# A change to a kernel

A Trainium2 kernel in Tile. Each change is traced through the code before it is run; then its result is given, and at the end why.

## The inputs

From the reference program:

~~~python
D_MODEL = 1024
BATCH = 1
SEQ = 256
DEPTH = 1
N_META = 16
EPS = 1e-6
BLOCK = 128
D_RNN = D_MODEL
RG_BLOCKS = 8
RG_BS = D_RNN // RG_BLOCKS
CONV_W = 4
RG_C = 8.0
MLA_HEADS = 16
Q_LORA = 384
KV_LORA = 256
QK_NOPE = 64
QK_ROPE = 32
V_DIM = 64
ROPE_BASE = 10000.0
PEER_HEADS = 8
PEER_NKEYS = 128
PEER_EXPERTS = PEER_NKEYS * PEER_NKEYS
PEER_QDIM = 256
PEER_TOPK = 16
IN_SIZES = (D_RNN, D_RNN, Q_LORA, KV_LORA, QK_ROPE, D_MODEL, D_MODEL)
IN_SPLITS = tuple(int(s) for s in np.cumsum(IN_SIZES)[:-1])
D_IN = int(sum(IN_SIZES))
DEPTH_2 = 2
N_A_LAYERS = DEPTH_2 // 2
N_B_LAYERS = DEPTH_2 - N_A_LAYERS
D_FF = ((8 * D_MODEL // 3) + 127) // 128 * 128
CONV_WIDTH = 31
HEAD_DIM = 128
N_HEADS = D_MODEL // HEAD_DIM
MOBA_BLOCK = 256
MOBA_TOPK = 3
Q_CHUNK = 32
RMS_EPS = 1e-6
LN_EPS = 1e-5
MACARON_WEIGHT = 0.5
NEG_INF = -1e30
_drawn_inputs = setup_inputs
def setup_inputs(seed=0):
    out = dict(first_inputs(seed))
    for name, value in second_inputs(seed + 1).items():
        if name != "x":
            out[name + "_2"] = value
    return out
def setup_inputs(seed=0):
    import zlib
    import numpy as np
    out = dict(_drawn_inputs(seed))
    spreads = {}
    factors = {'norm1_g': 3.36,
     'rg_ba': 8.0,
     'rg_bx': 6.246,
     'q_norm_g': 6.457,
     'kv_norm_g': 6.664,
     'final_g': 4.05,
     'ffn_norm_post_2': 3.606,
     'mix_norm_pre_2': 3.025,
     'mix_norm_post_2': 2.845,
     'conv_ln_b_2': 2.671,
     'kv_norm_2': 4.657,
     'norm2_g': 5.156,
     'conv_b_in_2': 4.89,
     'conv_b_dw_2': 3.556}
    for name, (base, spread) in spreads.items():
        noise = np.random.default_rng([zlib.crc32(name.encode()), seed]).standard_normal(out[name].shape)
        drawn = base * np.exp(spread * noise) if base else spread * noise
        out[name] = __import__('jax').numpy.asarray(drawn.astype(out[name].dtype))
    for name, factor in factors.items():
        out[name] = (out[name] * factor).astype(out[name].dtype)
    return out
~~~

## The kernel

This version passes the check below. Parts that the changes do not touch are left out, as marked.

~~~python
import math
from contextlib import ExitStack
import numpy as np
import concourse.bass as bass
import concourse.tile as tile
from concourse import mybir
F32 = mybir.dt.float32
F32R = mybir.dt.float32r
BF16 = mybir.dt.bfloat16
I32 = mybir.dt.int32
U32 = mybir.dt.uint32
AF = mybir.ActivationFunctionType
ALU = mybir.AluOpType
AX = mybir.AxisListType
PSUM = bass.MemoryType.PSUM
D = 1024
NM = 16
T = 256
TT = NM + T
NFF = 11
NEG = -1e30
EPS = 1e-6
G_NORM1, G_NORM2, G_FINAL, G_FPRE, G_FPOST, G_MPRE, G_MPOST, G_KV, G_BOUT = 0, 1, 2, 3, 7, 11, 13, 15, 16
P_CW, P_CB, P_BA, P_BX, P_LAM, P_BIN, P_DB, P_LG, P_LB, P_DW = 0, 4, 5, 6, 7, 8, 10, 11, 12, 13
# ... lines 25 to 33 stand in the diff
    nc = tc.nc
    with ExitStack() as ctx:
        try:
            _body(nc, tc, ctx, a, out, dbg)
        except Stop:
            pass
def _body(nc, tc, ctx, a, out, dbg):
    def pool(stack, name, bufs=1, space=None):
        cm = tc.tile_pool(name=name, bufs=bufs) if space is None else tc.tile_pool(name=name, bufs=bufs, space=space)
        p = cm.__enter__()
        stack.callback(cm.__exit__, None, None, None)
        return p
    def dump(name, ap):
        if dbg is not None and name in dbg:
            nc.sync.dma_start(dbg[name], ap)
    def stop(name):
        if dbg is not None and dbg.get("stop") == name:
            raise Stop()
    gp = pool(ctx, "glob")
    pp = pool(ctx, "psum", space=PSUM)
    def ps(tag):
        return pp.tile([128, 512], F32, name=tag, tag=tag, bufs={"pm": 2, "pt": 2, "pa": 4}[tag])
    def load_const(name, shape, src, dt=F32):
# ... lines 57 to 63 stand in the diff
    iota = load_const("iota", [128, 128], a["iota"])
    pv = load_const("pv", [128, NPV, 8], a["pv"])
    mhalf = gp.tile([128, 1], F32, name="mhalf")
    nc.vector.memset(mhalf, -0.5)
    small = pool(ctx, "small")
    class Stream:
        def __init__(self):
            self.pools = [(gp, 2, 3)]
            self.reset()
        def reset(self):
# ... lines 74 to 80 stand in the diff
            p, k = self.rseq[self.ri % len(self.rseq)]
            self.ri += 1
            raw = p.tile([128, 2048], F32, name="raw", tag=f"raw{k}", bufs=self.pools[k][1])
            dst = raw[:, :n]
            if len(src.shape) == 3:
                dst = dst.rearrange("p (c w) -> p c w", c=src.shape[1])
            nc.sync.dma_start(dst, src)
# ... lines 88 to 96 stand in the diff
                nc.vector.tensor_tensor(out=lo, in0=r, in1=hi.bitcast(F32), op=ALU.subtract)
                res.append((hi, lo))
            return res
    st = Stream()
    def cut(pair, c):
        return tuple(v.rearrange("p (c w) -> p c w", c=c) for v in pair)
# ... lines 103 to 107 left out
    def split_to(hi, lo, src):
        nc.scalar.activation(hi, src, AF.Copy)
        nc.vector.tensor_tensor(out=lo, in0=src, in1=hi.bitcast(F32), op=ALU.subtract)
    def rstd(parts, n, wk, rows=128, mul=None, eps=EPS):
        k = len(parts)
        ss = small.tile([128, 2], F32, name="ss", tag="ss", bufs=4)
        for i, p in enumerate(parts):
            sq = wk.tile([128, D], BF16, name="sq", tag="sq", bufs=1)
            nc.scalar.activation(sq[:rows, :p.shape[-1]], p, AF.Square, accum_out=ss[:rows, i:i + 1])
        r = small.tile([128, 1], F32, name="rs", tag="rs", bufs=4)
        if k == 2:
            nc.vector.tensor_tensor(out=r[:rows], in0=ss[:rows, 0:1], in1=ss[:rows, 1:2], op=ALU.add)
            src = r
        else:
            src = ss
        nc.vector.tensor_scalar(r[:rows], src[:rows, 0:1], 1.0 / n, eps, ALU.mult, ALU.add)
        r2 = small.tile([128, 1], F32, name="rr", tag="rr", bufs=6)
        nc.gpsimd.tensor_tensor(out=r2[:rows], in0=r[:rows], in1=mhalf[:rows], op=ALU.pow)
        if mul is not None:
            nc.vector.tensor_scalar(r2[:rows], r2[:rows], mul, None, ALU.mult)
        return r2
    def gain(i, wk, n=D, src=None, bufs=2):
        g = wk.tile([128, n], F32, name="gain", tag=f"gain{n}", bufs=bufs)
        s = a["gains"][i] if src is None else src
        nc.sync.dma_start(g, s.partition_broadcast(128))
        return g
    def transposes(src, nblk, dst_fn, rows=128):
        for b in range(0, nblk, 4):
            n = min(4, nblk - b)
            p = ps("pt")
# ... lines 138 to 145 left out
    def norm_T(src, g, hi, lo, off, wk, rows=128):
        r = rstd([src], D, wk, rows)
        xn = wk.tile([128, D], F32, name="xn", tag="xn", bufs=1)
        nc.vector.scalar_tensor_tensor(out=xn[:rows], in0=src, scalar=r[:rows], in1=g[:rows], op0=ALU.mult, op1=ALU.mult)
        transposes(xn, 8, to_pair(hi, lo, off, rows), rows)
    def gemm_i(srcs, rhs, evac, n, off=0, tag="pa"):
        for r, src in enumerate(srcs):
            p = [ps(tag) for _ in range(2)]
            for u, pair in enumerate(st.units(src)):
                wh, wl = cut(pair, 4)
                for cc in range(4):
                    c = u * 4 + cc
                    for ob in range(2):
                        s = slice(ob * 128, ob * 128 + 128)
                        mm3(p[ob][:, :n], (wh[:, cc, s], wl[:, cc, s]),
# ... lines 161 to 167 stand in the diff
        def go(c, pair, t):
            for half in range(2):
                s = slice(half * 512, half * 512 + 512)
# ... lines 171 to 177 stand in the diff
                    late.append((c, pair))
                else:
                    go(c, pair, 1)
        return acc, lambda: [go(c, pair, 1) for c, pair in late]
    def rows_src(w, n):
        v = w.rearrange("(n c p) d -> n p c d", c=2, p=128)
        return [v[i] for i in range(n)]
    def xt_tile():
        return gp.tile([128, 8, 256], F32R, name="xT", tag="xT", bufs=2)
    with ExitStack() as s1:
        bp = pool(s1, "b1")
        def S(shape, dt=F32, name="S"):
            t = bp.tile([128, 2200], dt, name=name, tag="S", bufs=13)
            n = 1
            for v in shape[1:]:
                n *= v
            v = t[:shape[0], :n]
            if len(shape) == 3:
                v = v.rearrange("p (c w) -> p c w", c=shape[1])
            return v
        def tmp(name, shape, bufs=2, dt=F32):
            return bp.tile(shape, dt, name=name, tag=name, bufs=bufs)
# ... lines 200 to 208 left out
        tiles = ((0, NM), (NM, 128), (NM + 128, 128))
# ... lines 210 to 218 left out
        nc.scalar.activation(az, az, AF.Exp, scale=-1.0)
# ... lines 220 to 253 left out
        def rope_rows(dst1, dst2, x1, x2, ri, n, heads):
            cs = rope[ri][:n, 0:16]
            sn = rope[ri][:n, 16:32]
            t1 = tmp("ropet", [128, 3, 256], 1)
# ... lines 258 to 267 left out
            p = {i: ps("pm" if len(tl) == 2 else "pa") for i in tl}
# ... lines 269 to 281 left out
        def ev_ckv(i, p):
# ... lines 283 to 291 left out
            pt = ps("pt")
# ... lines 293 to 310 left out
                p = ps("pa")
# ... lines 312 to 338 left out
        kT = [S([96, 8, TT], F32, f"kT{i}") for i in range(2)]
# ... lines 340 to 342 left out
            p = ps("pa")
# ... lines 344 to 357 left out
        wv = st.units(a["wkv"])
# ... lines 359 to 361 left out
                p = ps("pa")
# ... lines 363 to 371 left out
            pq = [ps("pm") for _ in range(2)]
# ... lines 373 to 381 left out
        qT = [S([96, 8, T], F32, f"qT{i}") for i in range(2)]
        for t in range(2):
            x1, x2 = qr[t][:, :, 64:80], qr[t][:, :, 80:96]
            rope_rows(x1, x2, x1, x2, t + 1, 128, 16)
            for h in range(0, 16, 4):
                pt = ps("pt")
# ... lines 388 to 394 left out
        gg = S([128, 8, T], F32, "gg")
# ... lines 396 to 399 left out
        for _ in rsteps:
# ... lines 401 to 409 left out
        scale = 96.0 ** -0.5
        orow = S([128, 2, D], F32, "orow")
        for h in range(16):
            if h % 2 == 0:
                k = h // 2
                gemm_i([a["win"][8 + k]], n1, ev_raw(sgr if k < 4 else sga, 2 * (k % 4)), T, NM)
            for t in range(2):
                nk = 144 + 128 * t
                nt = t + 1
                sp = ps("pm")
                nc.tensor.matmul(sp[:, :nk], qT[h // 8][:, h % 8, t * 128:(t + 1) * 128], kT[h // 8][:, h % 8, :nk], start=True, stop=True)
                sc = tmp("sc", [128, TT], 3)
                mxv = small.tile([128, 1], F32, name="mxv", tag="mxv", bufs=4)
                ms = mask[:, 0:144] if t == 0 else mask[:, 144:144 + TT]
# ... lines 424 to 430 stand in the diff
                    nc.tensor.transpose(pt[:, j * 128:(j + 1) * 128], sc[:, NM + j * 128:NM + (j + 1) * 128], ident)
                nc.tensor.transpose(pt[:NM, nt * 128:(nt + 1) * 128], sc[:, 0:NM], ident)
                pT = tmp("pT", [128, 3, 128], 2)
                nc.vector.tensor_copy(pT[:, :nt, :], pt[:, :nt * 128].rearrange("p (j t) -> p j t", j=nt))
                nc.scalar.activation(pT[:NM, 2, :], pt[:NM, nt * 128:(nt + 1) * 128], AF.Copy)
                po = ps("pa")
                hs = slice(h * 64, h * 64 + 64)
                for j in range(nt):
                    nc.tensor.matmul(po[:, :64], pT[:, j, :], vA[:, j, hs], start=j == 0, stop=False)
                nc.tensor.matmul(po[:, :64], pT[:NM, 2, :], vM[:, hs], start=False, stop=True)
                nc.vector.tensor_scalar(orow[:, t, hs], po[:, :64], rsum, None, ALU.mult)
# ... lines 442 to 456 stand in the diff
        oT = (S([128, 8, T], F32R, "oTh"), S([128, 8, T], F32R, "oTl"))
        for t in range(2):
            transposes(orow[:, t, :], 8, to_pair(oT[0], oT[1], t * 128, 128))
        mT = (xt_tile(), xt_tile())
        def ev_att(b, p):
            nc.vector.tensor_tensor(out=sga[:, b, :], in0=p, in1=sga[:, b, :], op=ALU.mult)
# ... lines 463 to 497 stand in the diff
        gemm_i([a["wpq"][i] for i in range(8)], xT, ev_q, T)
        for t in range(2):
            for g4 in range(4):
                p = ps("pm")
# ... lines 502 to 528 stand in the diff
                V.match_replace(wk1, Tv[:, h, k, 0:8], src, -3.4e38)
                yield
# ... lines 531 to 537 stand in the diff
                for i0, ni, nj, o in CAND:
                    d = dst[:, :, o:o + ni * nj].rearrange("p h (i j) -> p h i j", i=ni)
                    V.tensor_tensor(out=d, in0=bc(src[:, :, 0, i0:i0 + ni], nj),
                                    in1=src[:, :, 1, 0:nj].unsqueeze(2).to_broadcast([128, 8, ni, nj]), op=ALU.add)
                yield
            for h in range(8):
                c = cand[:, h, :]
                wk1 = wks[h % 2]
                V.max(tsv[:, h, 0:8], c)
                V.max_index(posu[:, h, 0:8], tsv[:, h, 0:8], c)
                V.match_replace(wk1[:, :NCAND], tsv[:, h, 0:8], c, -3.4e38)
# ... lines 549 to 558 stand in the diff
                V.tensor_tensor(out=eq, in0=eq, in1=cidx[:, h, :].unsqueeze(1).to_broadcast([128, 16, NCAND]), op=ALU.mult)
                V.tensor_reduce(fidx[:, h, :], eq, AX.X, ALU.add)
                yield
            f2 = fidx.rearrange("p h k -> p (h k)")
            V.tensor_copy(sli[:, 0], f2)
            V.tensor_scalar(sli[:, 1], sli[:, 0], 127, None, ALU.bitwise_and)
            V.tensor_scalar(sli[:, 0], sli[:, 0], 7, None, ALU.logical_shift_right)
            V.tensor_scalar(sl[:, 0].rearrange("p h k -> p (h k)"), sli[:, 0], -1.0, None, ALU.mult)
            V.tensor_copy(sl[:, 1].rearrange("p h k -> p (h k)"), sli[:, 1])
            yield
            e = sl[:, 2]
            V.tensor_tensor(out=e, in0=tsv, in1=tsv[:, :, 0:1].to_broadcast([128, 8, 16]), op=ALU.subtract)
            nc.scalar.activation(e, e, AF.Exp)
            sm = small.tile([128, 8], F32, name="sm", tag="sm", bufs=2)
            V.tensor_reduce(sm, e, AX.X, ALU.add)
            V.reciprocal(sm, sm)
            V.tensor_tensor(out=e, in0=e, in1=sm.unsqueeze(2).to_broadcast([128, 8, 16]), op=ALU.mult)
            yield
            p = ps("pt")
            for j in range(3):
# ... lines 579 to 620 stand in the diff
        ch = None
        late = []
        def vgo(ai, pair, cpair, t):
            for half in range(2):
                s = slice(half * 512, half * 512 + 512)
                ts_ = slice(t * 128, t * 128 + 128)
                mm3(acc[t][half], (cpair[0][:, ts_], cpair[1][:, ts_]), (pair[0][:, s], pair[1][:, s]), ai == 0, ai == 127)
        for n in range(64):
            if n % 2 == 0:
                ch = gp.tile([128, 2, 4, T], F32R, name="ch", tag="xT", bufs=2)
                split_to(ch[:, 0], ch[:, 1], C[:, 2 * n:2 * n + 4, :])
            for u, pair in enumerate(st.units(pvv[n])):
# ... lines 633 to 653 stand in the diff
        st.reset()
        def tmp(name, shape, bufs=2, dt=F32):
            return bp.tile(shape, dt, name=name, tag=name, bufs=bufs)
        def t256(name):
            return bp.tile([128, 256], F32, name=name, tag="t256", bufs=7)
        def Q(shape, dt=F32, name="Q"):
            t = bp.tile([128, 2048], dt, name=name, tag="Q", bufs=5)
            n = 1
            for v in shape[1:]:
                n *= v
            v = t[:shape[0], :n]
# ... lines 665 to 676 stand in the diff
                s = slice(half * 512, half * 512 + 512)
# ... lines 678 to 686 stand in the diff
                p = {t: ps("pm") for t in tl}
                for c in range(8):
                    pair = cut(guw[f][c // 2], 2)
                    for t in tl:
                        ts_ = slice(t * 128, t * 128 + 128)
                        mm3(p[t], (xT[0][:, c, ts_], xT[1][:, c, ts_]), (pair[0][:, c % 2, :], pair[1][:, c % 2, :]), c == 0, c == 7)
                for t in tl:
                    sg = t256("sg")
                    h = t256("hh")
# ... lines 696 to 702 left out
            def DN(t, f):
                hp = hT[t, f]
                for b in range(2):
                    pair = dnw[f][b]
# ... lines 707 to 709 left out
            pd = [[ps("pa") for _ in range(2)] for _ in range(2)]
# ... lines 711 to 713 left out
            for f in range(NFF):
                load(f)
                if f < last:
# ... lines 717 to 724 left out
                    dnw[f] = st.units(w[f, 2])
                else:
                    GU((0,), f)
                    DN(0, f - 1)
                    TR(0, f)
# ... lines 730 to 752 stand in the diff
        W30 = T + 30
        ud = tmp("ud", [128, 4, W30], 1)
        uh = Q([128, 4, W30], F32R, "uh")
        ul = Q([128, 4, W30], F32R, "ul")
        nc.vector.memset(ud[:, :, 0:30], 0.0)
        nc.vector.tensor_copy(uh[:, :, 0:30], ud[:, :, 0:30])
# ... lines 759 to 764 stand in the diff
        nc.vector.tensor_copy(dwh, split_w)
# ... lines 766 to 776 stand in the diff
            i = DVC.index(b)
            o = cv[:, b, :]
            nc.vector.tensor_scalar(o, ud[:, i, 0:T], pv[:, P_DW, b:b + 1], pv[:, P_DB, b:b + 1], ALU.mult, ALU.add)
            for k in range(1, 31):
                nc.vector.scalar_tensor_tensor(out=o, in0=ud[:, i, k:k + T], scalar=pv[:, P_DW + k, b:b + 1], in1=o, op0=ALU.mult, op1=ALU.add)
                if k % 8 == 0:
                    yield
            yield
        def ev_cin(b, k, p):
# ... lines 786 to 788 left out
            sg = t256("sg")
            nc.scalar.activation(sg, p, AF.Sigmoid, bias=pv[:, P_BIN + 1, b:b + 1])
            if b in DVC:
                o = ud[:, DVC.index(b), 30:]
            else:
                o = t256("up")
            nc.vector.scalar_tensor_tensor(out=o, in0=ev_cin.a, scalar=pv[:, P_BIN, b:b + 1], in1=sg, op0=ALU.add, op1=ALU.mult)
            if b not in DVC:
                i = PEC.index(b)
                split_to(uh[:, i, 30:], ul[:, i, 30:], o)
        def dv_chain():
# ... lines 800 to 838 stand in the diff
                s = slice(half * 512, half * 512 + 512)
                nc.vector.tensor_tensor(out=yr[:, s], in0=acc[t][half], in1=bout[:, s], op=ALU.add)
            r = rstd([yr], D, bp)
# ... lines 842 to 856 stand in the diff
        def ev_copy(dst, scale):
# ... lines 858 to 871 stand in the diff
        orow = Q([128, 2, D], F32, "orow2")
        for h in range(8):
            for t in range(2):
                nk = 128 * (t + 1)
                sp = ps("pm")
                nc.tensor.matmul(sp[:, :nk], qT[:, h, t * 128:(t + 1) * 128], kT[:, h, :nk], start=True, stop=True)
                sc = t256("sc2")
                mxv = small.tile([128, 1], F32, name="mxv", tag="mxv", bufs=4)
                av = al[:, 0:128] if t == 0 else al[:, 128:384]
                nc.vector.scalar_tensor_tensor(out=sc[:, :nk], in0=av, scalar=2.0 ** -(h + 1), in1=sp[:, :nk], op0=ALU.mult, op1=ALU.add)
                nc.vector.tensor_reduce(mxv, sc[:, :nk], AX.X, ALU.max, negate=True)
                rsum = small.tile([128, 1], F32, name="rsum", tag="rsum", bufs=4)
                nc.scalar.activation(sc[:, :nk], sc[:, :nk], AF.Exp, bias=mxv, accum_out=rsum)
                nc.vector.reciprocal(rsum, rsum)
                pt = ps("pt")
                for j in range(t + 1):
                    nc.tensor.transpose(pt[:, j * 128:(j + 1) * 128], sc[:, j * 128:(j + 1) * 128], ident)
                pT = tmp("pT2", [128, 2, 128], 3)
                nc.vector.tensor_copy(pT[:, :t + 1, :], pt[:, :nk].rearrange("p (j t) -> p j t", j=t + 1))
                po = ps("pa")
                hs = slice(h * 128, h * 128 + 128)
                for j in range(t + 1):
                    nc.tensor.matmul(po[:, :128], pT[:, j, :], vr[:, j, hs], start=j == 0, stop=j == t)
                nc.scalar.activation(orow[:, t, hs], po[:, :128], AF.Copy, scale=rsum)
# ... lines 896 to 911 stand in the diff
    def cols(w, width=256):
        k, n = w.shape
        return np.ascontiguousarray(w.reshape(k // 128, 128, n // width, width).transpose(2, 1, 0, 3)).reshape(n // width, 128, -1)
    d = {}
    d["x"] = g["x"][0]
# ... lines 917 to 924 left out
    wk = g["w_ukv"][0].reshape(2, 128, 16, 128)
# ... lines 926 to 946 left out
    ffn = np.empty((4, 11, 3, 128, 2048), f32)
# ... lines 948 to 982 left out
~~~

## The check

Each version is built for the chip and then run in the instruction-level simulator with its race detector on. The run must end, and the outputs must be finite and agree with the reference within bounds. A version can fail by a data race, a semaphore race, a deadlock, NaN or inf, wrong values, a read of memory that it has not written, or a refusal by the build. The simulator fills memory that was never written with NaN and refuses most reads of bytes that still belong to an earlier tile. Tile gives a tile its slot at its first write; tiles of one tag take their slots in the order in which the code first writes them, while other ready work may be reordered; a deadlock over slots is found when the kernel is built. The race detector takes semaphore waits and drains, with what follows from them, as order. Queue order serves between TensorE's matmuls and transposes, except in the row-tile case below; on another engine it does not order a compute instruction's write after an earlier compute instruction's read, whatever the distance. It also counts as data races, when nothing orders them, two engines on one PSUM bank and 32-partition quadrant, reads included; two matmuls from different row tiles of one tiling mode into one bank and quadrant; and two Pool instructions in which different Q7 cores both read or both write the same 16 partitions, the cores being counted from each operand's start partition. A wait on an engine's compute instruction covers its earlier compute instructions. Most reads of SBUF or PSUM bytes last written under another tensor's name are refused, padding included.

## Change 1, to the kernel above

~~~diff
--- before.py
+++ after.py
@@ -25,9 +25,10 @@
 NPV = P_DW + 31
 CAND = ((0, 1, 16, 0), (1, 1, 8, 16), (2, 1, 5, 24), (3, 1, 4, 29), (4, 1, 3, 33), (5, 3, 2, 36), (8, 8, 1, 42))
 NCAND = 50
-SPLIT = 64
-HSTEP = 3
-VSTEP = 2
+NACT = 2
+S0A, S0B = 19, 39
+S1A, S1B = 40, 62
+R0STEP, R1STEP = 4, 4
 class Stop(Exception):
     pass
 def body(tc, a, out, dbg=None):
@@ -57,7 +58,11 @@
         t = gp.tile(shape, dt, name=name)
         nc.sync.dma_start(t, src)
         return t
-    X = [gp.tile([128, D], F32, name=f"x{t}") for t in range(2)]
+    def x_tile():
+        return gp.tile([128, D], F32, name="x", tag="x", bufs=2)
+    X = [x_tile() for _ in range(2)]
+    dp = pool(ctx, "dram", space=bass.MemoryType.DRAM)
+    xd = dp.tile([128, 2, D], F32, name="xd")
     for t in range(2):
         nc.sync.dma_start(X[t], a["x"][t * 128:(t + 1) * 128])
     ident = load_const("ident", [128, 128], a["ident"])
@@ -74,7 +79,7 @@
             self.rseq = [(p, k) for k, (p, r, w) in enumerate(self.pools) for _ in range(r)]
             self.wseq = [(p, k) for k, (p, r, w) in enumerate(self.pools) for _ in range(w)]
             self.ri = self.wi = 0
-        def units(self, src, shape=None):
+        def units(self, src, alloc=None):
             n = 1
             for s in src.shape[1:]:
                 n *= s
@@ -88,9 +93,13 @@
             res = []
             h = n // 2
             for u in range(2):
-                p, k = self.wseq[self.wi % len(self.wseq)]
-                self.wi += 1
-                ws = p.tile([128, 2, 1024], F32R, name="ws", tag=f"ws{k}", bufs=self.pools[k][2])
+                if alloc is not None and alloc[1] > 0:
+                    alloc[1] -= 1
+                    ws = alloc[0]()
+                else:
+                    p, k = self.wseq[self.wi % len(self.wseq)]
+                    self.wi += 1
+                    ws = p.tile([128, 2, 1024], F32R, name="ws", tag=f"ws{k}", bufs=self.pools[k][2])
                 hi, lo = ws[:, 0, :h], ws[:, 1, :h]
                 r = raw[:, u * h:(u + 1) * h]
                 nc.scalar.activation(hi, r, AF.Copy)
@@ -161,7 +170,7 @@
                             (rhs[0][:, c, off:off + n], rhs[1][:, c, off:off + n]), c == 0, c == 7)
             for ob in range(2):
                 evac(2 * r + ob, p[ob][:, :n])
-    def gemm_rows(lhs, srcs, tail=2):
+    def gemm_rows(lhs, srcs, tail=2, alloc=None):
         n = 2 * len(srcs)
         acc = [[ps("pa") for _ in range(2)] for _ in range(2)]
         late = []
@@ -171,7 +180,7 @@
                 mm3(acc[t][half], (lhs[0][:, c, t * 128:(t + 1) * 128], lhs[1][:, c, t * 128:(t + 1) * 128]),
                     (pair[0][:, s], pair[1][:, s]), c == 0, c == n - 1)
         for r, src in enumerate(srcs):
-            for u, pair in enumerate(st.units(src)):
+            for u, pair in enumerate(st.units(src, alloc)):
                 c = 2 * r + u
                 go(c, pair, 0)
                 if c >= n - tail:
@@ -424,7 +433,7 @@
                 nc.vector.tensor_tensor_reduce(sc[:, :nk], sp[:, :nk], ms, 1.0, -3e38, ALU.add, ALU.max, mxv)
                 nc.vector.tensor_scalar(mxv, mxv, -scale, None, ALU.mult)
                 rsum = small.tile([128, 1], F32, name="rsum", tag="rsum", bufs=4)
-                nc.scalar.activation(sc[:, :nk], sc[:, :nk], AF.Exp, bias=mxv, scale=scale, accum_out=rsum)
+                last_exp = nc.scalar.activation(sc[:, :nk], sc[:, :nk], AF.Exp, bias=mxv, scale=scale, accum_out=rsum)
                 nc.vector.reciprocal(rsum, rsum)
                 pt = ps("pt")
                 for j in range(nt):
@@ -442,15 +451,19 @@
         if dbg is not None:
             dump("orow", orow)
             stop("orow")
+        def after(i, j):
+            tc.add_manual_dep(i.ins, j.ins.name, mybir.DependencyInfo(mybir.DependencyClass.NoSync, mybir.DependencyReason.DATA), reason="order")
         for b in range(0, 8, 2):
-            nc.scalar.activation(gg[:, b:b + 2, :], gg[:, b:b + 2, :], AF.Gelu_apprx_tanh)
+            i = nc.scalar.activation(gg[:, b:b + 2, :], gg[:, b:b + 2, :], AF.Gelu_apprx_tanh)
+            after(i, last_exp)
         yT = (xt_tile(), xt_tile())
         for b in range(8):
             nc.vector.tensor_tensor(out=gg[:, b, :], in0=gg[:, b, :], in1=hr[:, b, NM:], op=ALU.mult)
             split_to(yT[0][:, b, :], yT[1][:, b, :], gg[:, b, :])
         for v in (sgr, sga):
             for b in range(0, 8, 4):
-                nc.scalar.activation(v[:, b:b + 4, :], v[:, b:b + 4, :], AF.Sigmoid)
+                j = nc.scalar.activation(v[:, b:b + 4, :], v[:, b:b + 4, :], AF.Sigmoid)
+                after(j, i)
         def ev_rnn(b, p):
             nc.vector.tensor_tensor(out=sgr[:, b, :], in0=p, in1=sgr[:, b, :], op=ALU.mult)
         gemm_i([a["wrnn"][i] for i in range(4)], yT, ev_rnn, T)
@@ -463,35 +476,26 @@
             nc.vector.tensor_tensor(out=sga[:, b, :], in0=sga[:, b, :], in1=sgr[:, b, :], op=ALU.add)
             split_to(mT[0][:, b, :], mT[1][:, b, :], sga[:, b, :])
         gemm_i([a["watt"][i] for i in range(4)], oT, ev_att, T)
-        acc, late = gemm_rows(mT, rows_src(a["wout"], 4))
-        def add_acc(t):
+        g2 = gain(G_NORM2, bp, bufs=1)
+        acc, late = gemm_rows(mT, rows_src(a["wout"], 4), 8, [lambda: S([128, 2, 1024], F32R, "wsS"), 5])
+        xT = (xt_tile(), xt_tile())
+        def finish(t):
             for half in range(2):
                 s = slice(half * 512, half * 512 + 512)
                 nc.vector.tensor_tensor(out=X[t][:, s], in0=X[t][:, s], in1=acc[t][half], op=ALU.add)
-        add_acc(0)
+            nc.sync.dma_start(xd[:, t, :], X[t])
+            norm_T(X[t], g2, xT[0], xT[1], t * 128, bp)
+        finish(0)
         late()
-        add_acc(1)
+        finish(1)
         dump("h1", X[0])
         stop("h1")
-        g2 = gain(G_NORM2, bp, bufs=1)
-        xT = (xt_tile(), xt_tile())
-        for t in range(2):
-            norm_T(X[t], g2, xT[0], xT[1], t * 128, bp)
     with ExitStack() as s2:
         cp = pool(s2, "peer")
         C = cp.tile([128, 128, T], F32, name="C")
-        class Arena:
-            def __init__(self, lo, hi):
-                self.v = C[:, lo:hi, :].rearrange("p a t -> p (a t)")
-                self.o = 0
-            def take(self, n):
-                self.o += n
-                assert self.o <= self.v.shape[1]
-                return self.v[:, self.o - n:self.o]
-        qT = C[:, 112:128, :]
-        sc = Arena(96, 112).take(4096).rearrange("p (t s n) -> p t s n", t=2, s=16)
-        ar = Arena(80, 96)
-        keys = ar.take(256).rearrange("p (s n) -> p s n", s=2)
+        qT = C[:, 40:56, :]
+        keys = C[:, 56:58, 0:128]
+        sc = [C[:, 96:112, 128:256], C[:, 80:96, 128:256]]
         nc.sync.dma_start(keys, a["keys"])
         def ev_q(b, p):
             nc.vector.tensor_copy(qT[:, b, :], p)
@@ -502,27 +506,29 @@
                 for j in range(4):
                     s = g4 * 4 + j
                     nc.tensor.matmul(p[:, j * 128:(j + 1) * 128], qT[:, s, t * 128:(t + 1) * 128], keys[:, s % 2, :], start=True, stop=True)
-                nc.scalar.activation(sc[:, t, g4 * 4:(g4 + 1) * 4, :], p.rearrange("p (s n) -> p s n", s=4), AF.Copy)
+                nc.scalar.activation(sc[t][:, g4 * 4:(g4 + 1) * 4, :], p.rearrange("p (s n) -> p s n", s=4), AF.Copy)
         idT = cp.tile([128, 3, T], F32, name="idT")
-        Tv = ar.take(256).rearrange("p (h s k) -> p h s k", h=8, s=2)
-        Iu = ar.take(256).bitcast(U32).rearrange("p (h s k) -> p h s k", h=8, s=2)
-        If = ar.take(256).rearrange("p (h s k) -> p h s k", h=8, s=2)
-        cand = ar.take(8 * NCAND).rearrange("p (h n) -> p h n", h=8)
-        cidx = ar.take(8 * NCAND).rearrange("p (h n) -> p h n", h=8)
-        eqs = [ar.take(16 * NCAND).rearrange("p (k n) -> p k n", k=16) for _ in range(1)]
-        wks = [ar.take(128) for _ in range(2)]
-        tsv = ar.take(128).rearrange("p (h k) -> p h k", h=8)
-        posu = ar.take(128).bitcast(U32).rearrange("p (h k) -> p h k", h=8)
-        posf = ar.take(128).rearrange("p (h k) -> p h k", h=8)
-        sl = ar.take(384).rearrange("p (j h k) -> p j h k", j=3, h=8)
-        sli = ar.take(256).bitcast(I32).rearrange("p (j n) -> p j n", j=2)
+        niota = cp.tile([128, 128], F32, name="niota")
+        nc.vector.tensor_scalar(niota, iota, -1.0, None, ALU.mult)
+        Tv = C[:, 112:120, 192:224].rearrange("p h (s k) -> p h s k", s=2)
+        If = C[:, 120:128, 192:224].rearrange("p h (s k) -> p h s k", s=2)
+        Iu = C[:, 120:128, 192:224].bitcast(U32).rearrange("p h (s k) -> p h s k", s=2)
+        cand = C[:, 96:104, 128:128 + NCAND]
+        cidx = C[:, 104:112, 128:128 + NCAND]
+        eq = C[:, 112:128, 128:128 + NCAND]
+        tsv = C[:, 112:120, 224:240]
+        posu = C[:, 120:128, 224:240].bitcast(U32)
+        posf = C[:, 120:128, 240:256]
+        wks = [cp.tile([128, 128], F32, name=f"wk{i}") for i in range(2)]
+        sl = cp.tile([128, 3, 8, 16], F32, name="sl")
+        sli = cp.tile([128, 2, 128], I32, name="sli")
         def bc(v, k):
             return v.unsqueeze(3).to_broadcast([128, v.shape[1], v.shape[2], k])
         def routing(t):
             V = nc.vector
             for s in range(16):
                 h, k = s // 2, s % 2
-                src = sc[:, t, s, :]
+                src = sc[t][:, s, :]
                 wk1 = wks[s % 2]
                 V.max(Tv[:, h, k, 0:8], src)
                 V.max_index(Iu[:, h, k, 0:8], Tv[:, h, k, 0:8], src)
@@ -531,7 +537,7 @@
                 V.max(Tv[:, h, k, 8:16], wk1)
                 V.max_index(Iu[:, h, k, 8:16], Tv[:, h, k, 8:16], wk1)
                 yield
-            V.tensor_copy(If.rearrange("p h s k -> p (h s k)"), Iu.rearrange("p h s k -> p (h s k)"))
+            V.tensor_copy(If, Iu)
             V.tensor_scalar(If[:, :, 0, :], If[:, :, 0, :], 128.0, None, ALU.mult)
             yield
             for src, dst in ((Tv, cand), (If, cidx)):
@@ -549,10 +555,9 @@
                 V.max(tsv[:, h, 8:16], wk1[:, :NCAND])
                 V.max_index(posu[:, h, 8:16], tsv[:, h, 8:16], wk1[:, :NCAND])
                 yield
-            V.tensor_copy(posf.rearrange("p h k -> p (h k)"), posu.rearrange("p h k -> p (h k)"))
+            V.tensor_copy(posf, posu)
             fidx = sl[:, 0]
             for h in range(8):
-                eq = eqs[0]
                 V.tensor_tensor(out=eq, in0=posf[:, h, :].unsqueeze(2).to_broadcast([128, 16, NCAND]),
                                 in1=iota[:, :NCAND].unsqueeze(1).to_broadcast([128, 16, NCAND]), op=ALU.is_equal)
                 yield
@@ -579,42 +584,59 @@
                 nc.tensor.transpose(p[:, j * 128:(j + 1) * 128], sl[:, j].rearrange("p h k -> p (h k)"), ident)
             nc.scalar.activation(idT[:, :, t * 128:(t + 1) * 128], p[:, :384].rearrange("p (j t) -> p j t", j=3), AF.Copy)
             yield
-        def scatter(lo, hi):
-            w = hi - lo
-            for q in range(64):
-                oh = cp.tile([128, 4, 128 + SPLIT], F32, name="oh", tag="oh", bufs=3)
-                t0 = q * 4
-                nc.vector.tensor_tensor(out=oh[:, :, 0:128], in0=iota.unsqueeze(1).to_broadcast([128, 4, 128]),
-                                        in1=idT[:, 1, t0:t0 + 4].unsqueeze(2).to_broadcast([128, 4, 128]), op=ALU.is_equal)
-                for k in range(4):
-                    t = t0 + k
-                    o = oh[:, k, 128:128 + w]
-                    nc.scalar.activation(o, iota[:, lo:hi], AF.Abs, bias=idT[:, 0, t:t + 1])
+        def scatter(t0, bound):
+            oh = x_tile().rearrange("p (q w) -> p q w", q=4)
+            nc.vector.tensor_tensor(out=oh[:, :, 0:128], in0=iota.unsqueeze(1).to_broadcast([128, 4, 128]),
+                                    in1=idT[:, 1, t0:t0 + 4].unsqueeze(2).to_broadcast([128, 4, 128]), op=ALU.is_equal)
+            for k in range(4):
+                t = t0 + k
+                o = oh[:, k, 128:256]
+                if k < NACT:
+                    nc.scalar.activation(o, iota, AF.Abs, bias=idT[:, 0, t:t + 1])
                     nc.scalar.activation(o, o, AF.Relu, bias=idT[:, 2, t:t + 1], scale=-4.0)
-                p = ps("pm")
-                for k in range(4):
-                    nc.tensor.matmul(p[:, k * w:(k + 1) * w], oh[:, k, 0:128], oh[:, k, 128:128 + w], start=True, stop=True)
-                cs = C[:, lo:hi, t0:t0 + 4]
-                nc.vector.tensor_tensor(out=cs, in0=p[:, :4 * w].rearrange("p (q a) -> p a q", q=4), in1=cs, op=ALU.mult)
-                yield
-        def chain():
-            for t in range(2):
-                yield from routing(t)
-            yield from scatter(0, SPLIT)
-        steps = chain()
-        order = list(range(40)) + list(range(56, 64)) + list(range(48, 56)) + list(range(40, 48))
-        for n in order:
+                else:
+                    nc.vector.tensor_scalar(o, niota, idT[:, 0, t:t + 1], idT[:, 2, t:t + 1], ALU.is_equal, ALU.mult)
+            p = ps("pm")
+            for k in range(4):
+                nc.tensor.matmul(p[:, k * 128:(k + 1) * 128], oh[:, k, 0:128], oh[:, k, 128:256], start=True, stop=True)
+            v = p.rearrange("p (q a) -> p a q", q=4)
+            cs = C[:, 0:bound, t0:t0 + 4]
+            nc.vector.tensor_tensor(out=cs, in0=v[:, 0:bound, :], in1=cs, op=ALU.mult)
+            if bound < 128:
+                nc.scalar.activation(C[:, bound:128, t0:t0 + 4], v[:, bound:128, :], AF.Copy)
+        r0, r1 = routing(0), routing(1)
+        plan = {}
+        for k in range(32):
+            plan.setdefault(S0A + k * (S0B - S0A) // 32, []).append(k * 4)
+            plan.setdefault(S1A + k * (S1B - S1A) // 32, []).append(128 + k * 4)
+        done = 0
+        for n in range(64):
             p = ps("pa")
             for u, pair in enumerate(st.units(a["peer_u"][n])):
                 wh, wl = cut(pair, 8)
                 for c in range(8):
                     mm3(p[:, u * 256:(u + 1) * 256], (wh[:, c, :], wl[:, c, :]), (xT[0][:, c, :], xT[1][:, c, :]), c == 0, c == 7)
-            nc.scalar.activation(C[:, 2 * n:2 * n + 2, :], p.rearrange("p (a t) -> p a t", a=2), AF.Gelu_apprx_tanh)
-            for _ in range(HSTEP):
-                next(steps, None)
-        for _ in steps:
-            pass
-        steps = scatter(SPLIT, 128)
+            v = p.rearrange("p (a t) -> p a t", a=2)
+            cn = C[:, 2 * n:2 * n + 2, :]
+            if done:
+                hb = cp.tile([128, 2, T], F32, name="hb", tag="hb", bufs=2)
+                nc.scalar.activation(hb[:, :, :done], v[:, :, :done], AF.Gelu_apprx_tanh)
+                nc.vector.tensor_tensor(out=cn[:, :, :done], in0=hb[:, :, :done], in1=cn[:, :, :done], op=ALU.mult)
+            if done < T:
+                nc.scalar.activation(cn[:, :, done:], v[:, :, done:], AF.Gelu_apprx_tanh)
+            for _ in range(R0STEP if n < S0A else R1STEP):
+                if next(r0, 0) == 0:
+                    next(r1, 0)
+            if n == S0A - 1:
+                for _ in r0:
+                    pass
+            if n == S1A - 1:
+                for _ in r1:
+                    pass
+            for t0 in plan.get(n, []):
+                scatter(t0, 2 * n + 2)
+                done = t0 + 4
+        assert done == T
         dump("idT", idT)
         acc = [[ps("pa") for _ in range(2)] for _ in range(2)]
         pvv = a["peer_v"].rearrange("(n a j) d -> n j a d", a=2, j=128)
@@ -633,21 +655,40 @@
                 ai = 2 * n + u
                 cpair = (ch[:, 0, ai % 4, :], ch[:, 1, ai % 4, :])
                 vgo(ai, pair, cpair, 0)
-                if ai >= 126:
+                if ai >= 125:
                     late.append((ai, pair, cpair))
                 else:
                     vgo(ai, pair, cpair, 1)
-            for _ in range(VSTEP):
-                next(steps, None)
-            if 2 * n + 4 >= SPLIT:
-                for _ in steps:
-                    pass
-        add_acc(0)
+        def crow(k, n=1):
+            return C[:, 4 * k:4 * (k + n), :].rearrange("p a t -> p (a t)")
+        class Spare:
+            k = 4
+            def tile(self, shape, dt, name, tag, bufs):
+                if name == "sq":
+                    return crow(8)[:, 0:512].bitcast(BF16)
+                self.k += 1
+                return crow(self.k)
+        spare = Spare()
+        hres = crow(0, 2).rearrange("p (t d) -> p t d", t=2)
+        nc.sync.dma_start(hres, xd)
+        gf, gn = crow(2), crow(3)
+        nc.sync.dma_start(gf, a["gains"][G_FINAL].partition_broadcast(128))
+        nc.sync.dma_start(gn, a["gains"][G_FPRE].partition_broadcast(128))
+        X = [x_tile() for _ in range(2)]
+        xT = (xt_tile(), xt_tile())
+        def finish2(t):
+            for half in range(2):
+                s = slice(half * 512, half * 512 + 512)
+                nc.vector.tensor_tensor(out=X[t][:, s], in0=hres[:, t, s], in1=acc[t][half], op=ALU.add)
+            r = rstd([X[t]], D, spare)
+            nc.vector.scalar_tensor_tensor(out=X[t], in0=X[t], scalar=r, in1=gf, op0=ALU.mult, op1=ALU.mult)
+            norm_T(X[t], gn, xT[0], xT[1], t * 128, spare)
+        finish2(0)
         for v in late:
             vgo(*v, 1)
-        add_acc(1)
-    dump("peer", X[0])
-    stop("peer")
+        finish2(1)
+    dump("b1", X[0])
+    stop("b1")
     with ExitStack() as s3:
         bp = pool(s3, "b2")
         st.pools.append((bp, 1, 5))
@@ -665,12 +706,6 @@
             if len(shape) == 3:
                 v = v.rearrange("p (c w) -> p c w", c=shape[1])
             return v
-        gf = gain(G_FINAL, bp)
-        for t in range(2):
-            r = rstd([X[t]], D, bp)
-            nc.vector.scalar_tensor_tensor(out=X[t], in0=X[t], scalar=r, in1=gf, op0=ALU.mult, op1=ALU.mult)
-        dump("b1", X[0])
-        stop("b1")
         def post(t, acc, g, mul):
             r = rstd(acc, D, bp, mul=mul)
             for half in range(2):
@@ -678,9 +713,17 @@
                 y = tmp("y", [128, 512])
                 nc.vector.scalar_tensor_tensor(out=y, in0=acc[half], scalar=r, in1=g[:, s], op0=ALU.mult, op1=ALU.mult)
                 nc.vector.tensor_tensor(out=X[t][:, s], in0=X[t][:, s], in1=y, op=ALU.add)
-        def ffn(i, xT, gpre):
+        class Pre:
+            def __init__(self, items):
+                self.g = [gain(gi, bp, bufs=3) for gi, _ in items]
+                self.xT = [(alloc(), alloc()) for _, alloc in items]
+            def __call__(self, t):
+                for g, x in zip(self.g, self.xT):
+                    norm_T(X[t], g, x[0], x[1], t * 128, bp)
+        def ffn(i, xT, nxt):
             w = a["ffn"][i]
-            gpost = gain(G_FPOST + i, bp)
+            gpost = gain(G_FPOST + i, bp, bufs=3)
+            nx = nxt()
             guw, dnw, hh, hT = {}, {}, {}, {}
             pd = None
             def GU(tl, f):
@@ -730,23 +773,19 @@
                     dnw[f] = st.units(w[f, 2])
                     DN(0, f)
                     post(0, pd[0], gpost, 0.5)
+                    nx(0)
                     GU((1,), f)
                     DN(1, f - 1)
                     TR(1, f)
                     DN(1, f)
             post(1, pd[1], gpost, 0.5)
-        def pre(gi, alloc):
-            g = gain(gi, bp)
-            xT = (alloc(), alloc())
-            for t in range(2):
-                norm_T(X[t], g, xT[0], xT[1], t * 128, bp)
-            return xT
+            nx(1)
+            return nx.xT
         def q_tile():
             return Q([128, 8, 256], F32R, "xT2")
-        ffn(0, pre(G_FPRE + 0, xt_tile), None)
+        xT, = ffn(0, xT, lambda: Pre([(G_MPRE + 0, q_tile)]))
         dump("f0", X[0])
         stop("f0")
-        xT = pre(G_MPRE + 0, q_tile)
         cv = Q([128, 8, T], F32, "cv")
         PEC = (1, 3, 5, 7)
         DVC = (0, 2, 4, 6)
@@ -759,6 +798,8 @@
         nc.vector.tensor_copy(ul[:, :, 0:30], ud[:, :, 0:30])
         ones = tmp("ones", [128, 128], 1)
         nc.vector.memset(ones, 1.0 / D)
+        ones1 = tmp("ones1", [128, 128], 1)
+        nc.vector.memset(ones1, 1.0 / 128)
         dwh = tmp("dwh", [128, 31, 8], 1, F32R)
         dwl = tmp("dwl", [128, 31, 8], 1)
         split_w = pv[:, P_DW:P_DW + 31, :]
@@ -766,11 +807,11 @@
         nc.vector.tensor_tensor(out=dwl, in0=split_w, in1=dwh.bitcast(F32), op=ALU.subtract)
         def dwconv_pe(b):
             i = PEC.index(b)
-            p = ps("pt")
+            p = ps("pm")
             for k in range(31):
-                dg = tmp("diag", [128, 2, 128], 6, F32R)
+                dg = tmp("diag", [128, 2, 128], 4, F32R)
                 nc.scalar.activation(dg[:, 0, :], ident, AF.Copy, scale=dwh[:, k, b:b + 1].bitcast(F32))
-                nc.scalar.activation(dg[:, 1, :], ident, AF.Copy, scale=dwl[:, k, b:b + 1])
+                nc.vector.tensor_scalar(dg[:, 1, :], ident, dwl[:, k, b:b + 1], None, ALU.mult)
                 mm3(p[:, :T], (dg[:, 0, :], dg[:, 1, :]), (uh[:, i, k:k + T], ul[:, i, k:k + T]), k == 0, k == 30)
             nc.scalar.activation(cv[:, b, :], p[:, :T], AF.Identity, bias=pv[:, P_DB, b:b + 1])
         def dwconv_v(b):
@@ -800,39 +841,52 @@
             for b in DVC:
                 yield from dwconv_v(b)
         dsteps = dv_chain()
+        yT = (xt_tile(), xt_tile())
+        gpost = gain(G_MPOST + 0, bp, bufs=3)
+        bout = gain(G_BOUT, bp, bufs=3)
+        nx = Pre([(G_FPRE + 1, q_tile)])
+        st1 = []
+        def stats(b, sh):
+            if not st1:
+                p = ps("pm")
+                nc.tensor.matmul(p[:, :T], ones1, cv[:, b, :], start=True, stop=True)
+                nc.scalar.activation(sh, p[:, :T], AF.Copy)
+                st1.extend([tps("pt"), tps("pt")])
+            nc.vector.tensor_tensor(out=cv[:, b, :], in0=cv[:, b, :], in1=sh, op=ALU.subtract)
+            sq = t256("sqc")
+            nc.scalar.activation(sq, cv[:, b, :], AF.Square)
+            for p, v in zip(st1, (cv[:, b, :], sq)):
+                nc.tensor.matmul(p[:, :T], ones, v, start=stats.n == 0, stop=stats.n == 7)
+            stats.n += 1
+        stats.n = 0
+        tps = ps
+        shift = tmp("shift", [128, T], 1)
         for b in range(8):
             gemm_i([a["wcin"][b]], xT, lambda k, p, b=b: ev_cin(b, k, p), T)
             for _ in range(2):
                 next(dsteps, None)
-        for b in PEC:
-            dwconv_pe(b)
+            if b >= 4:
+                dwconv_pe(PEC[b - 4])
         for _ in dsteps:
             pass
         dump("cv", cv)
-        pmu = ps("pt")
-        for b in range(8):
-            nc.tensor.matmul(pmu[:, :T], ones, cv[:, b, :], start=b == 0, stop=b == 7)
-        mu = t256("mu")
-        nc.scalar.activation(mu, pmu[:, :T], AF.Copy)
-        pvr = ps("pt")
-        for b in range(8):
-            nc.vector.tensor_tensor(out=cv[:, b, :], in0=cv[:, b, :], in1=mu, op=ALU.subtract)
-            sq = t256("sqc")
-            nc.scalar.activation(sq, cv[:, b, :], AF.Square)
-            nc.tensor.matmul(pvr[:, :T], ones, sq, start=b == 0, stop=b == 7)
-        rs = t256("rs_")
+        for b in (0, 2, 1, 3, 4, 5, 7, 6):
+            stats(b, shift)
+        mz, rs, t1 = t256("mz"), t256("rs_"), t256("t1")
         eps5 = tmp("eps5", [128, 1], 1)
         nc.vector.memset(eps5, 1e-5)
-        nc.scalar.activation(rs, pvr[:, :T], AF.Sqrt, bias=eps5)
+        nc.vector.tensor_copy(mz, st1[0][:, :T])
+        nc.vector.tensor_tensor(out=t1, in0=mz, in1=mz, op=ALU.mult)
+        nc.vector.tensor_tensor(out=t1, in0=st1[1][:, :T], in1=t1, op=ALU.subtract)
+        nc.vector.tensor_scalar(t1, t1, 0.0, None, ALU.max)
+        nc.scalar.activation(rs, t1, AF.Sqrt, bias=eps5)
         nc.vector.reciprocal(rs, rs)
-        yT = (xt_tile(), xt_tile())
         for b in range(8):
+            nc.vector.tensor_tensor(out=cv[:, b, :], in0=cv[:, b, :], in1=mz, op=ALU.subtract)
             nc.vector.tensor_tensor(out=cv[:, b, :], in0=cv[:, b, :], in1=rs, op=ALU.mult)
             nc.scalar.activation(cv[:, b, :], cv[:, b, :], AF.Silu, bias=pv[:, P_LB, b:b + 1], scale=pv[:, P_LG, b:b + 1])
             split_to(yT[0][:, b, :], yT[1][:, b, :], cv[:, b, :])
-        acc, late = gemm_rows(yT, rows_src(a["wcout"], 4), 4)
-        gpost = gain(G_MPOST + 0, bp)
-        bout = gain(G_BOUT, bp)
+        acc, late = gemm_rows(yT, rows_src(a["wcout"], 4), 8)
         def post_c(t):
             yr = tmp("xn", [128, D], 1)
             for half in range(2):
@@ -842,15 +896,17 @@
             nc.vector.scalar_tensor_tensor(out=yr, in0=yr, scalar=r, in1=gpost, op0=ALU.mult, op1=ALU.mult)
             nc.vector.tensor_tensor(out=X[t], in0=X[t], in1=yr, op=ALU.add)
         post_c(0)
+        nx(0)
         late()
         post_c(1)
+        nx(1)
+        xT, = nx.xT
         dump("conv", X[0])
         stop("conv")
-        ffn(1, pre(G_FPRE + 1, q_tile), None)
-        ffn(2, pre(G_FPRE + 2, xt_tile), None)
+        xT, = ffn(1, xT, lambda: Pre([(G_FPRE + 2, xt_tile)]))
+        xkv, xq = ffn(2, xT, lambda: Pre([(G_KV, q_tile), (G_MPRE + 1, q_tile)]))
         dump("f2", X[0])
         stop("f2")
-        xkv = pre(G_KV, q_tile)
         kT = Q([128, 8, T], F32, "kT2")
         qT = Q([128, 8, T], F32, "qT2")
         vr = Q([128, 2, D], F32, "vr")
@@ -858,14 +914,13 @@
             def fn(b, p):
                 nc.scalar.activation(dst[:, b, :], p, AF.Copy, scale=scale)
             return fn
-        acc, late = gemm_rows(xkv, rows_src(a["wv"], 4), 4)
+        acc, late = gemm_rows(xkv, rows_src(a["wv"], 4), 8)
         for t in range(2):
             for half in range(2):
                 nc.scalar.activation(vr[:, t, half * 512:half * 512 + 512], acc[t][half], AF.Copy)
             if t == 0:
                 late()
         gemm_i([a["wk"][i] for i in range(4)], xkv, ev_copy(kT, 1.0), T)
-        xq = pre(G_MPRE + 1, xt_tile)
         gemm_i([a["wq"][i] for i in range(4)], xq, ev_copy(qT, 128.0 ** -0.5), T)
         al = tmp("alibi", [128, 384], 1)
         nc.sync.dma_start(al, a["alibi"])
@@ -896,16 +951,22 @@
         oT = (xt_tile(), xt_tile())
         for t in range(2):
             transposes(orow[:, t, :], 8, to_pair(oT[0], oT[1], t * 128, 128))
-        acc, late = gemm_rows(oT, rows_src(a["wo"], 4), 4)
-        gpost = gain(G_MPOST + 1, bp)
+        acc, late = gemm_rows(oT, rows_src(a["wo"], 4), 8)
+        gpost = gain(G_MPOST + 1, bp, bufs=3)
+        nx = Pre([(G_FPRE + 3, q_tile)])
         post(0, acc[0], gpost, None)
+        nx(0)
         late()
         post(1, acc[1], gpost, None)
+        nx(1)
+        xT, = nx.xT
         dump("attn", X[0])
         stop("attn")
-        ffn(3, pre(G_FPRE + 3, q_tile), None)
-        for t in range(2):
-            nc.sync.dma_start(out[t * 128:(t + 1) * 128], X[t])
+        class NoPre:
+            xT = None
+            def __call__(self, t):
+                nc.sync.dma_start(out[t * 128:(t + 1) * 128], X[t])
+        ffn(3, xT, NoPre)
 def pack(i):
     g = {k: np.asarray(v) for k, v in i.items()}
     f32 = np.float32
~~~

### Trace

1. Hunks in order.
 - Constants: SPLIT, HSTEP and VSTEP give way to NACT, S0A/S0B, S1A/S1B and R0STEP/R1STEP.
 - X becomes tag "x" with bufs 2, and a DRAM tile `xd` is added.
 - `units` and `gemm_rows` take `alloc`; weights may sit in tag "S".
 - Attention: `last_exp` and manual deps order the Gelu and Sigmoid work.
 - End of s1: tail 8 with five S tiles; `finish(t)` adds, stores to `xd` and writes xT between the two halves.
 - s2: scratch moves into slices of C, plus cp tiles wk0/wk1, sl, sli, niota and hb.
 - Scatter moves into the peer_u loop, with `oh` taken from tag "x".
 - End of s2: late from ai 125; X, the gains and the norm scratch lie in C rows.
 - s3: `Pre` replaces `pre`; gain bufs become 3; diag bufs become 4; the conv statistics change.
 - s3 attention: xkv and xq both come from `q_tile`, tag "Q", bufs 5.
 - The output is stored by `NoPre`.

2. Weights in s1. `wout` gives 4 sources, 2 units each, so 8 pairs. With `n = 8` and `tail = 8`, `c >= 0` always holds and all 8 pairs live until `late()`. Five come from S, where `alloc[1]` goes 5,4,3,2,1,0. The remaining three use ws of gp, whose third field is 3. Nothing else is streamed before `late()`, so 5+3 suffices. The S view is 2048 of 2200 words, split by `c=2`, and `ws[:, 0, :h]` with h = 1024 fits.

3. xT in `finish(0)`. Can writing xT before `late()` starve, since mT fills both "xT" slots? The evacuation to xT waits until the late matmuls have read mT. The transposes ahead of it need two "pt" banks for their two groups, and pt has two. The late matmuls need only held weights, mT and `acc[1]`, and none of those depends on xT. Ready work may pass the blocked evacuation, so mT is released and this closes.

4. Peer scratch in C.
 - qT is rows 40 to 55, and keys are rows 56 and 57, columns 0 to 127. Loop step n writes rows 2n and 2n+1, so row 40 is reached at n = 20, after the score matmuls in code order, and all of it is under the one name C.
 - sc[0] is rows 96 to 111 and sc[1] rows 80 to 95, both in columns 128 to 255.
 - cand and cidx lie in sc[0]'s rows. Does routing(1) clobber unread scores? Its scores are in rows 80 to 95, apart from cand. routing(0) fills cand after its 16 score steps have read sc[0].
 - By n = 18 routing(0) is finished; scatters start at n = 19 with t0 = 0 and bound 40. The copy writes rows 40 to 127, columns 0 to 3, clear of columns from 128 up.
 - At n = 61 routing(1) is drained. Scatters at t0 from 128 begin at S1A = 62; with S1B also 62, all 32 land at n = 62. This order contradicts the hunk, which sets `S1A, S1B = 40, 62`; the next step corrects it.

5. Correction: S1A is 40, so routing(1) is drained by n = 39 and the 32 later scatters spread over n = 40 to 61. Step k = 0 gives 40, and k = 31 gives 40 + 31*22//32 = 61. For the first half, 19 + 31*20//32 = 38, so `done` reaches 128 at n = 38 and 256 at n = 61, and the assertion holds. At n = 62 `done < T` is false and all columns go through hb. At n = 40 row 80 is written, after sc[1] has been read. Every column of every row is written before ch reads it.

6. End of s2. Late pairs are ai 125, 126 and 127: three ws slots of three. `ch` for ai 124 to 127 holds one xT slot until `late`; the xT[1] write waits for it, and the late matmuls do not wait on xT. The C rows used are crow 0 to 3, 5, 6 and 8, all read by the ch splits earlier under the same name C. Closed.

7. s3 streamed weights: 3 + 5 = 8 ws slots, and tail 8 holds eight pairs with nothing streamed between. Gains: `ffn(2)` needs gpost plus two Pre gains, three slots of three. The byte total cannot be formed, since the transposing lines of `ffn` are left out.

8. Tag "Q", bufs 5, walked in order of first write. After ffn(0): xT2 hi and lo (2), then cv, uh, ul, making 5. `nx(0)` in the conv part writes two more after uh, ul and the first pair have been read; free. ffn(1) reads that pair and hands on xt tiles. ffn(2) then runs `Pre([(G_KV, q_tile), (G_MPRE + 1, q_tile)])`: four Q tiles, xkv hi/lo and xq hi/lo. cv and the rest are dead, so there is room.

9. Next come `kT`, `qT` and `vr`, each a Q tile. First writes: vr, by the evacuation of the wv product, takes the fifth slot. Occupied now: xkv 2, xq 2, vr 1. Then `gemm_i([a["wk"][i] for i in range(4)], xkv, ev_copy(kT, 1.0), T)` runs. Does xkv free a slot before kT's first write? kT is first written by the evacuation of r = 0, while r = 1, 2 and 3 still read xkv. vr lives until the attention matmuls, and xq until the wq product.

10. Can r = 1 to 3 run ahead of that evacuation, as in step 3? Each r takes `p = [ps(tag) for _ in range(2)]` with tag "pa", and "pa" has bufs 4. r = 0 fills two banks and r = 1 the other two. r = 2 needs a bank that only the evacuations of r = 0 and r = 1 release. Those evacuations need kT's slot; the slot needs xkv released; xkv is released only after r = 3's matmuls. The xq route is no exit either: wq's products also use "pa", behind wk's in tag order, and write qT, which follows kT in tag Q. The wait closes into a ring on every schedule. Before the change, xq came from `pre(G_MPRE + 1, xt_tile)`, so Q held only xkv, vr, kT and qT: five exactly.

11. Remaining places, briefly. In the conv statistics, st1 holds both pt banks, and `dwconv_pe` now uses pm; the shift product takes one pm. mz, rs and t1 fit the 7-slot t256. The attn part's `nx` pair in Q follows the wq product. Nothing there precedes the ring.

12. Forecast. The fault of steps 9 and 10 is independent of timing and would be met when slots are assigned at build: kT waits on xkv, whose last readers wait on the PSUM banks that kT's write must empty. No earlier fault was found, though the space total stays unformed. A deadlock over slots is expected.

Verdict before the run: it deadlocks (chance of passing: 4 in 100).

### Result

The version deadlocked.

~~~text
DeadlockException: Deadlock detected!
Tile kT2_17292 (needed by I-17489, InstActivation from kernel.py::915) is waiting for a slot of tag 'Q' of pool 'b2' (bufs=5); all of that tag's slots are held by vr_17294, xT2_15838, xT2_15839, xT2_15840, xT2_15841.
Tile ws_17798 (needed by I-17799, InstActivation from kernel.py::105) is waiting for a slot of tag 'ws1' of pool 'b2' (bufs=5); all of that tag's slots are held by ws_17558, ws_17615, ws_17618, ws_17675, ws_17678.
Tile raw_18260 (needed by I-18261, InstDMACopy from kernel.py::92) is waiting for a slot of tag 'raw1' of pool 'b2' (bufs=1); all of that tag's slots are held by raw_17853.
Tile pa_17551 (needed by I-17561, InstMatmult from kernel.py::114) is waiting for a slot of tag 'pa' (without tag= or offset=, a tile's tag is its name) of pool 'psum' (bufs=4); all of that tag's slots are held by pa_17431, pa_17432, pa_17491, pa_17492.
Tile ws_17795 (needed by I-17796, InstActivation from kernel.py::105) is waiting for a slot of tag 'ws0' of pool 'glob' (bufs=3); all of that tag's slots are held by ws_17555, ws_17735, ws_17738.
Tile raw_18240 (needed by I-18241, InstDMACopy from kernel.py::92) is waiting for a slot of tag 'raw0' of pool 'glob' (bufs=2); all of that tag's slots are held by raw_17793, raw_18220.
If the tiles on a line above must be live at the same time, raise bufs= for their tag or give some of them another tag.
  line 1040, in kernel: with tile.TileContext(nc) as tc:
~~~

## Trying a fix

Steps 9 and 10 found it: `kT2_17292` lacks a "Q" slot, held by `vr_17294` and `xT2_15838` to `xT2_15841`, the `xkv` and `xq` pairs; `pa_17551` completes the ring. The repair must return `xq` to tag "xT", off "Q".

~~~diff
--- before.py
+++ after.py
@@ -905,5 +905,5 @@
         stop("conv")
         xT, = ffn(1, xT, lambda: Pre([(G_FPRE + 2, xt_tile)]))
-        xkv, xq = ffn(2, xT, lambda: Pre([(G_KV, q_tile), (G_MPRE + 1, q_tile)]))
+        xkv, xq = ffn(2, xT, lambda: Pre([(G_KV, q_tile), (G_MPRE + 1, xt_tile)]))
         dump("f2", X[0])
         stop("f2")
~~~

"Q" then holds xkv's pair, vr, kT and qT: five of five, with no added space. The new risk is that `ffn(2)` still reads its input from both "xT" slots when `nx(0)` writes xq. Two "pt" banks wait, but `GU((1,), f)` needs only "pm" and loaded weights, so its matmuls should release the input. The left-out lines of `ffn`, and races or values the deadlock hid, remain the doubt. Chance of passing: 85 in 100.

The patched version passed the check.

The run confirms that taking `xq` out of "Q" breaks the ring and that `nx(0)` can wait on "xT"; no chip run was made. It does not prove the changed hunks singly. The patch cures the fault, giving up part of an overlap: `xq`'s first half now waits for `GU((1,), f)`. The try's "must" is too strong: giving `kT` another tag, off "Q", is another place.

## Why change 1 failed

The rule, from the check's text and the message: a tag has `bufs` slots, and a tile takes one at its first write and holds it until its last use is done. Before the change `xq` was in another tag, off "Q", so `kT` always found a free slot. Its norm also came after the wk product, but the patched version still makes `xq` inside `ffn(2)` and passes, so the other tag alone is enough. The `ws` and `raw` lines of the message are most likely weights backing up behind the ring.

On a chip. The build stops while the instructions are being ordered, so no program exists and nothing reaches a chip.

The trace in hindsight. Steps 9 and 10 decided it, and they hold. Step 4 is false in "with S1B also 62, all 32 land at n = 62": S1A is 40, so routing(1) is drained by n = 39, not 61, and the 32 scatters spread over n = 40 to 61, as step 5 recounts. Step 4 also says "so row 40 is reached at n = 20"; the scatter's copy with bound 40 already writes row 40 at n = 19, still after the score matmuls in code order. Step 1 is false in placing X in C rows: `X = [x_tile() for _ in range(2)]` takes tag "x" of `gp`, and it is the reloaded residual `hres` that lies in C. Step 8 lists cv ahead of uh and ul, though the code writes uh and ul first; its count of five stands. The patched version keeps every other line of the change, so its pass settles for the check the space total that step 7 could not form and the doubts closed in steps 2, 3 and 6.

To carry over. When a change puts more tiles into a shared tag, or makes its tiles live earlier or longer, count that tag's live tiles at each first write. Where the count is already full, check whether the remaining uses of every holder wait, through any resource, on the blocked write; here the resource was the PSUM banks that the write must empty.
